# A change to a kernel

A Trainium2 kernel in raw Bass. Each change is traced through the code before it is run; then its result is given, and at the end why.

## The inputs

From the reference program:

~~~python
D_MODEL = 2048
BATCH = 1
SEQ = 512
DEPTH = 2
DEC_BATCH = 1
DEC_SEQ = 64
PAST_LEN = 512
CHUNK = 64
Q_BLOCK = 128
N_A_LAYERS = DEPTH // 2
N_B_LAYERS = DEPTH - N_A_LAYERS
FOX_HEADS = 16
FOX_HEAD_DIM = D_MODEL // FOX_HEADS
FOX_WIDTH = FOX_HEADS * FOX_HEAD_DIM
FOX_IN = 4 * FOX_WIDTH + FOX_HEADS
FOX_FORGET_BIAS = 3.0
MLA_HEADS = 16
Q_LORA_RANK = 512
KV_LORA_RANK = 512
QK_NOPE_DIM = 128
QK_ROPE_DIM = 64
V_HEAD_DIM = 128
MLA_WIDTH = MLA_HEADS * V_HEAD_DIM
MLA_IN = Q_LORA_RANK + MLA_WIDTH
MLA_SCALE = (QK_NOPE_DIM + QK_ROPE_DIM) ** -0.5
FOX_SCALE = FOX_HEAD_DIM ** -0.5
ROPE_THETA = 10000.0
NORM_EPS = 1e-6
NEG_INF = -1e30
kernel_name = 'yoco_fox_mla_streaming_encoder'
~~~

The reference program's inputs, by name, type and shape:

~~~text
x_prompt: float32 [1, 512, 2048]
x_sample: float32 [1, 64, 2048]
cache_fox_k: float32 [1, 1, 512, 16, 128]
cache_fox_v: float32 [1, 1, 512, 16, 128]
cache_fox_logf: float32 [1, 1, 512, 16]
cache_mla_ckv: float32 [1, 512, 512]
cache_mla_krope: float32 [1, 512, 64]
fox_norm_g: float32 [1, 2048]
fox_w_in: float32 [1, 2048, 8208]
fox_b_f: float32 [1, 16]
fox_q_norm_g: float32 [1, 128]
fox_k_norm_g: float32 [1, 128]
fox_w_out: float32 [1, 2048, 2048]
kv_norm_g: float32 [2048]
mla_w_dkv: float32 [2048, 576]
mla_ckv_norm_g: float32 [512]
mla_krope_norm_g: float32 [64]
mla_w_ukv: float32 [512, 16, 256]
mla_knope_norm_g: float32 [128]
mla_norm_g: float32 [1, 2048]
mla_w_in: float32 [1, 2048, 2560]
mla_qa_norm_g: float32 [1, 512]
mla_w_uq: float32 [1, 512, 16, 192]
mla_qnope_norm_g: float32 [1, 128]
mla_qrope_norm_g: float32 [1, 64]
mla_w_out: float32 [1, 2048, 2048]
~~~

## The kernel

This version passes the check below. Parts that the changes do not touch are left out, as marked.

~~~python
from contextlib import ExitStack
import numpy as np
import concourse.bass as bass
from concourse import mybir
F32 = mybir.dt.float32
F32R = mybir.dt.float32r
BF16 = mybir.dt.bfloat16
ALU = mybir.AluOpType
ACT = mybir.ActivationFunctionType
AX = mybir.AxisListType
P = 128
D_MODEL, SEQ, NEW, PAST = 2048, 512, 64, 512
HEADS, HD = 16, 128
LAT, ROPE = 512, 64
CHUNK = 64
EPS = 1e-6
FOX_SCALE = float(HD) ** -0.5
# ... lines 18 to 23 stand in the diff
KT = D_MODEL // P
# ... lines 25 to 27 left out
TIME = SEQ + PAST + NEW
SAMP = PAST + NEW
BR = HD + ROPE
class Sig:
    def __init__(self, sem, per=1, unit=1, credit=0):
        self.sem, self.per, self.unit, self.credit = sem, per, unit, credit
    def grant(self, eng):
        eng.sem_inc(self.sem, self.credit * self.unit)
    def wait(self, eng, step, k):
        v = (step * self.per + k + self.credit) * self.unit
        if not isinstance(v, int) or v > 0:
            eng.wait_ge(self.sem, v)
# ... lines 40 to 43 left out
        return eng.matmul(out, x, ident, start=True, stop=True)
# ... lines 45 to 55 left out
        self.base = (nc.sbuf_base + 63) // 64 * 64
        self.limit = nc.sbuf_usable_end
        self.X = self.base
        self.Y = self.X + 73728
        self.W = self.Y + 40960
        self.bank = [ctx.enter_context(nc.psum_tensor(f"bank{b}", [P, 512], F32)) for b in range(8)]
# ... lines 62 to 68 left out
        def place(name, shape, dt=F32):
            t = self.at(name, shape, dt, cur[0])
            cur[0] += (int(np.prod(shape[1:])) * (2 if dt == BF16 else 4) + 63) // 64 * 64
            return t
        place.cur = cur
        return place
    def sem(self, name, per=1, unit=1, credit=0):
        handle = self.nc.alloc_semaphore(name)
        self.used.append(handle)
        return Sig(handle, per, unit, credit)
# ... lines 79 to 89 left out
    def __init__(self, c, tag, src, steps_, units, kk, n, raw, act, gain, place, slots=2):
        self.slots = slots
        self.c, self.src, self.steps, self.units, self.kk, self.n, self.raws = c, src, steps_, units, kk, n, raw
        self.hi, self.lo, self.smp = act
# ... lines 94 to 109 left out
        raw, hi = self.raw[u % self.raws], self.whi[u % self.slots]
# ... lines 111 to 119 left out
        raw, hi, lo = self.raw[u % self.raws], self.whi[u % self.slots], self.wlo[u % self.slots]
# ... lines 121 to 147 left out
def three(hi_a, lo_a, hi_b, lo_b):
    return [(hi_a, hi_b), (hi_a, lo_b), (lo_a, hi_b)]
class Transposer:
    def __init__(self, c, tag, src, act, ident, kt, banks=(0, 1, 2, 3), smp_banks=(4, 5)):
        self.banks, self.smp_banks = banks, smp_banks
        self.c, self.src, self.ident, self.kt = c, src, ident, kt
        self.hi, self.lo, self.smp = act
# ... lines 155 to 157 left out
    def jobs(self):
# ... lines 159 to 163 left out
        full = []
# ... lines 165 to 187 left out
    def act(self, eng):
        for i, b, ks, s, _ in self.jobs():
            src, hi, lo = self.views(b, ks, s)
            eng.wait_ge(self.turned.sem, i + 1)
            eng.activation(hi, src, ACT.Copy).then_inc(self.hi_out.sem, 1)
    def dve(self, eng):
        for i, b, ks, s, _ in self.jobs():
            src, hi, lo = self.views(b, ks, s)
            eng.wait_ge(self.hi_out.sem, i + 1)
            eng.tensor_tensor(lo, src, hi.bitcast(F32), ALU.subtract).then_inc(self.lo_out.sem, 1)
def block_a(c, K):
    nc, d = c.nc, c.dram
    place = c.packer(c.W)
# ... lines 201 to 210 left out
    lf = place("a_lf", [HEADS, TIME])
# ... lines 212 to 224 stand in the diff
            sp.dma_start(K.ident[:], d["ident"]).then_inc(consts.sem, 16)
            for t in range(TT):
                sp.dma_start(x[0:rows(t), t, :], d["x"][0:rows(t), t, :]).then_inc(x_in[t].sem, 16)
            for dst, name in K.loads:
# ... lines 229 to 238 stand in the diff
            pool.memset(ss[:], 1.0).then_inc(zero.sem, 1)
# ... lines 240 to 247 stand in the diff
            pool.wait_ge(r0.sem, 1)
            pool.tensor_tensor(rstd[:], ss[:], half[:], ALU.pow).then_inc(r1.sem, 1)
        @block.scalar
        def _(act_):
            act_.wait_ge(zero.sem, 1)
            for t in range(TT):
# ... lines 254 to 256 left out
                act_.activation(junk[0:rows(t), :], x[0:rows(t), t, :], ACT.Square,
# ... lines 258 to 266 stand in the diff
            T.act(act_)
# ... lines 268 to 271 left out
            act_.activation(fbs[:, 1, :], c.bank[7][32:32 + HEADS, 0:NEW], ACT.Copy).then_inc(f_mv.sem, 1)
# ... lines 273 to 285 stand in the diff
            dve.wait_ge(r1.sem, 1)
            for t in range(TT):
                dve.tensor_scalar(x[0:rows(t), t, :], x[0:rows(t), t, :], rstd[0:rows(t), t:t + 1], None,
                                  ALU.mult).then_inc(xh.sem, 1)
# ... lines 290 to 302 left out
            dve.wait_ge(f_sum.sem, 4)
# ... lines 304 to 325 stand in the diff
            pe.wait_ge(xh.sem, TT)
# ... lines 327 to 337 left out
            pe.wait_ge(logs.sem, 2)
            for t in range(TT):
                n, a = rows(t), (t * P if t < SM else SEQ + PAST)
                op = pe.transpose(c.bank[0][0:n, t * HEADS:(t + 1) * HEADS], lf[:, a:a + n], K.ident[0:HEADS, 0:HEADS])
# ... lines 342 to 367 stand in the diff
class FoxHead:
    NAMES = ["new_qk", "q", "k", "s3", "s2", "s1", "s0", "sa", "sb", "p0", "p1", "p2", "p3", "pn", "g", "o", "on",
             "ont"]
    SLOTS = [7, 8, 9, 12, 14, 16, 18, 20, 21, 25, 26, 27, 28, 29, 30, 32, 34, 37]
    SPLITS = ["cache_k", "new_qk", "q", "k", "p0", "p1", "p2", "p3", "pn"]
    def __init__(self, c, K, place):
        self.c, self.K = c, K
# ... lines 375 to 387 left out
        self.pn = place("b_pn", [NEW, SAMP])
# ... lines 389 to 393 left out
        self.on = place("b_on", [NEW, HD])
        self.gate = place("b_gate", [P, TT, HD])
# ... lines 396 to 402 stand in the diff
        self.took_lo = s("b_took_lo")
        self.took_smp = s("b_took_smp")
# ... lines 405 to 411 stand in the diff
        self.hi_done = s("b_hi_done", len(self.SPLITS))
        self.ck_lo = s("b_ck_lo")
        self.new_max = s("b_new_max", 2)
        self.negmax = s("b_negmax", TT)
# ... lines 416 to 419 left out
        self.zero = s("b_zero")
# ... lines 421 to 426 left out
    def wait_ready(self, eng, g, name):
        b, k = self._nth(name)
        self.ready[b].wait(eng, g, k)
# ... lines 430 to 439 left out
    def split_views(self, name):
# ... lines 441 to 452 left out
        if name[0] == "p":
            j = int(name[1])
            hi, lo = self.pt[j]
# ... lines 456 to 464 left out
        for src, hi, lo in self.split_views(name):
# ... lines 466 to 473 left out
        for src, hi, lo in self.split_views(name):
# ... lines 475 to 506 left out
    def act_exp(self, eng, g, name):
        b = self.bank(name)
        if name in ("sa", "sb"):
# ... lines 510 to 521 stand in the diff
        self.release(eng.activation(self.gt[:], self.bank("g")[:, :], ACT.Copy), "g")
    def act_new_out_lo(self, eng, g):
        self.wait_ready(eng, g, "on")
        src = self.bank("on")[NEW:2 * NEW, 0:256].rearrange("p (a d) -> p a d", a=2)
        eng.activation(self.on_lo[:], src, ACT.Copy).then_inc(self.on_moved.sem, 1)
    def act_new_out(self, eng, g, dst):
        self.wait_ready(eng, g, "ont")
        self.release(eng.activation(dst[:, g, SEQ:], self.bank("ont")[:, 0:NEW], ACT.Copy), "ont")
    def dve_sums(self, eng, g):
# ... lines 531 to 536 left out
        eng.tensor_scalar(self.ss[:], self.ss[:], 1.0 / HD, EPS, ALU.mult, ALU.add).then_inc(self.var.sem, 1)
# ... lines 538 to 552 left out
    def dve_gate(self, eng, g):
        self.tanh.wait(eng, g, 1)
        for n, t in ((P, slice(0, NT)), (NEW, slice(SM, TT))):
            y = self.gate[0:n, t, :]
            op = eng.scalar_tensor_tensor(y, y, 1.0, self.raw[0:n, t, 3, :], ALU.add, ALU.mult)
# ... lines 558 to 573 stand in the diff
        self.inv.wait(eng, g, 1)
        eng.reciprocal(self.ri[:], self.rs[:]).then_inc(self.inv.sem, 1)
# ... lines 576 to 585 left out
    def dve_new_out(self, eng, g):
        self.on_moved.wait(eng, g, 1)
        src = self.bank("on")[0:NEW, 0:256].rearrange("p (a d) -> p a d", a=2)
        self.release(eng.tensor_tensor(self.on_sum[:], src, self.on_lo[:], ALU.add), "on")
        self.wait_out_of(eng, g, "on")
        eng.tensor_tensor(self.on[:], self.on_sum[:, 0, :], self.on_sum[:, 1, :], ALU.add).then_inc(self.on_added.sem, 1)
        self.on_added.wait(eng, g, 1)
        eng.tensor_tensor(self.on[:], self.on[:], self.gate[0:NEW, SM, :], ALU.mult).then_inc(self.on_added.sem, 2)
    def pe_job(self, eng, g, name):
        K, b = self.K, self.bank(name)
# ... lines 596 to 600 left out
        elif name in ("q", "k"):
            for t in range(NT):
                op = eng.transpose(b[:, t * P:(t + 1) * P], self.raw[:, t, "qk".index(name), :], K.ident[:, :])
        elif name in ("s0", "s1", "s2", "s3"):
            i = int(name[1])
# ... lines 606 to 629 stand in the diff
                n = rows(t)
                op = turn(eng, b[0:n, t * NEW:(t + 1) * NEW], self.pn[:, t * P:t * P + n], K.ident[0:NEW, 0:NEW], t == 0)
        elif name[0] == "p":
            j = int(name[1])
            self.wait_out_of(eng, g, "s0")
# ... lines 635 to 659 left out
def block_b(c, K, proj):
    nc, d = c.nc, c.dram
    place = c.packer(c.W)
    act = K.act
    G = Gemm(c, "b", d["w_fox"], HEADS, KT // UK, UK, 512, RAW_FOX, act, K.g_fox, place)
    H = FoxHead(c, K, place)
# ... lines 666 to 669 left out
    zero = H.zero
    with nc.Block() as block:
        @block.sync
        def _(sp):
            def body(h, last, g):
# ... lines 675 to 688 left out
                if h is not None:
                    if g is not None:
                        H.ck_lo.wait(sp, g, 1)
# ... lines 692 to 697 stand in the diff
# ... lines 698 to 706 left out
        def _(pool):
            pool.tensor_scalar(K.gq[:], K.gq[:], FOX_SCALE, None, ALU.mult).then_inc(zero.sem, 1)
            pool.memset(H.ss[:], 1.0).then_inc(zero.sem, 1)
            pool.memset(H.rs[:], 1.0).then_inc(zero.sem, 1)
            pool.memset(H.half[:], -0.5).then_inc(zero.sem, 1)
# ... lines 712 to 724 stand in the diff
# ... lines 725 to 855 left out
        place = c.packer(base)
# ... lines 857 to 868 left out
        hi, _, smp = self.act
# ... lines 870 to 874 left out
        hi, lo, smp = self.act
# ... lines 876 to 887 left out
        c, G, F, res, tmp = self.c, self.G, self.finish, self.res, self.tmp
# ... lines 889 to 968 left out
class FinishC:
    def __init__(self, c, K, tag, place, rows_out):
        self.c, self.K, self.rows_out = c, K, rows_out
# ... lines 972 to 978 left out
        self.init, self.total = c.sem("c_init"), c.sem("c_total")
# ... lines 980 to 989 left out
        K = self.K
# ... lines 991 to 1003 left out
    def act_step(self, act_, n):
        if n == 0:
            act_.wait_ge(self.init.sem, 2)
        for t in range(TT):
# ... lines 1008 to 1010 left out
            act_.activation(self.sq[0:rows(t), t, :], self.x1[0:rows(t), t, n * 512:(n + 1) * 512], ACT.Square,
                            accum_out=self.ss4[0:rows(t), t, n:n + 1]).then_inc(self.squared.sem, 1)
# ... lines 1013 to 1041 left out
class Shared:
    def __init__(self, c):
        y = c.packer(c.Y)
        self.c = (y("c_hi", [P, LT, SEQ], F32R), y("c_lo", [P, LT, SEQ], F32R), y("c_smp", [P, LT, 2 * NEW], F32R))
        self.pc = (y("pc_hi", [P, LT, PAST], F32R), y("pc_lo", [P, LT, PAST], F32R))
        self.g_ckv = y("g_ckv", [P, LAT])
        self.cos, self.sin = y("cos", [P, 2, TT, ROPE // 2]), y("sin", [P, 2, TT, ROPE // 2])
# ... lines 1049 to 1055 stand in the diff
def rotate(eng, dst, x, cos, sin, tmp, wait_tmp, sig):
    H = ROPE // 2
# ... lines 1058 to 1064 left out
def block_d(c, K, S):
    nc, d = c.nc, c.dram
    place = c.packer(S.base)
# ... lines 1068 to 1073 left out
    kr = place("d_kr", [P, TT, ROPE])
    rt = place("d_rt", [P, 4, TT, ROPE // 2])
    lat_lo = place("d_lo", [NEW, 512])
    pkr = place("d_pkr", [ROPE, PAST])
# ... lines 1078 to 1084 left out
    init, loads = s("d_init"), s("d_loads", unit=16)
    took, took_lo, took_smp = s("d_took", NT), s("d_took_lo"), s("d_took_smp")
    added = s("d_added")
    sqd, sums, var, rst = s("d_sqd"), s("d_sums"), s("d_var", 2), s("d_rst")
    normed, scaled_kr, prods, kr_done = s("d_normed"), s("d_scaled_kr"), s("d_prods"), s("d_kr_done")
    out = s("d_out", unit=16)
    past_hi, past_lo = s("d_past_hi"), s("d_past_lo")
    kr_t, kr_hi, kr_lo = s("d_kr_t"), s("d_kr_hi"), s("d_kr_lo")
# ... lines 1093 to 1102 left out
    with nc.Block() as block:
        @block.sync
        def _(sp):
# ... lines 1106 to 1112 left out
            for i, G, n, u in flat:
# ... lines 1114 to 1116 left out
                if i == 2 and u == 4:
# ... lines 1118 to 1121 left out
                    sp.dma_start(d["out_kr"][:, 0:NT, :], kr[:, 0:NT, :]).then_inc(out.sem, 16)
                    sp.dma_start(d["out_kr"][0:NEW, SM, :], kr[0:NEW, SM, :]).then_inc(out.sem, 16)
# ... lines 1124 to 1127 left out
        @block.gpsimd
# ... lines 1129 to 1135 stand in the diff
                    rst.wait(pool, 0, 1)
                pool.tensor_scalar(ss[:, 0:TT], ss[:, 0:TT], 1.0 / LAT, EPS, ALU.mult, ALU.add).then_inc(var.sem, 1)
                pool.tensor_scalar(ss[:, TT:], ss[:, TT:], 1.0 / ROPE, EPS, ALU.mult, ALU.add).then_inc(var.sem, 1)
                var.wait(pool, g, 2)
                pool.tensor_tensor(rstd[:], ss[:], half[:], ALU.pow).then_inc(rst.sem, 1)
        @block.scalar
        def _(act_):
            act_.wait_ge(init.sem, 2)
            Gd.make_hi(act_, 0, 0)
            for i, G, n, u in flat:
                if (i, u) != (0, 0) and u:
                    G.make_hi(act_, n, u)
                if i in (2, 3) and u == 1:
# ... lines 1149 to 1151 left out
                    w = LAT + ROPE if g == 0 else LAT
                    act_.activation(sq[:, :, 0:w], raw[:, :, 0:w], ACT.Square).then_inc(sqd.sem, 1)
# ... lines 1154 to 1165 stand in the diff
                    if i + 1 < len(order):
                        order[i + 1][0].make_hi(act_, order[i + 1][1], 0)
                    if i <= 2:
                        a, w = (i * 288, 288) if i < 2 else (0, LAT)
                        if i == 2:
                            act_.wait_ge(out.sem, 64)
                            act_.wait_ge(kr_lo.sem, 1)
                        for t in range(NT):
                            G.done.wait(act_, n, t + 1)
                            act_.activation(raw[:, t, a:a + w], c.bank[t][:, 0:w], ACT.Copy,
                                            scale=K.rstd1[:, t:t + 1]).then_inc(took.sem, 1)
                        G.used.wait(act_, n, U)
                        act_.activation(raw[0:NEW, SM, a:a + w], c.bank[SM][NEW:2 * NEW, 0:w], ACT.Copy).then_inc(took_lo.sem, 1)
                    else:
# ... lines 1180 to 1184 left out
                        for t in range(NT):
                            G.done.wait(act_, n, t + 1)
                            act_.activation(gate[:, t, :], c.bank[t][:, :], ACT.Tanh,
                                            scale=K.half_rstd1[:, t:t + 1]).then_inc(th.sem, 1)
# ... lines 1189 to 1193 left out
                        act_.activation(gate[0:NEW, SM, :], lat_lo[:], ACT.Tanh,
                                        scale=K.half_rstd1[0:NEW, SM:TT]).then_inc(th.sem, 1)
        @block.vector
        def _(dve):
            dve.wait_ge(init.sem, 2)
            Gd.make_lo(dve, 0, 0)
            for i, G, n, u in flat:
                if (i, u) != (0, 0) and u:
                    G.make_lo(dve, n, u)
                if i in (2, 3) and u == 2:
# ... lines 1204 to 1207 left out
                    dve.tensor_reduce(ss[:, 0:TT], sq[:, :, 0:LAT], AX.X, ALU.add).then_inc(sums.sem, 1)
                    rst.wait(dve, g, 1)
                    dve.wait_ge(loads.sem, 16 * n_loads)
# ... lines 1211 to 1217 left out
                if i == 2 and u == 3:
# ... lines 1219 to 1222 left out
                    dve.wait_ge(scaled_kr.sem, 1)
# ... lines 1224 to 1239 stand in the diff
                    if i + 1 < len(order):
                        order[i + 1][0].make_lo(dve, order[i + 1][1], 0)
                    if i <= 2:
# ... lines 1243 to 1247 left out
                        dve.tensor_scalar(x, x, K.rstd1[0:NEW, SM:TT], None, ALU.mult).then_inc(took_smp.sem, 1)
                    else:
                        g = i - 3
                        for t in range(NT):
                            th.wait(dve, g, t + 1)
                            y = gate[:, t, :]
                            dve.scalar_tensor_tensor(y, y, 1.0, c.bank[t][:, :], ALU.add,
                                                     ALU.mult).then_inc(gated.sem, 1)
# ... lines 1256 to 1288 left out
def block_e(c, K, S, gates_stored):
    nc, d = c.nc, c.dram
    place = c.packer(c.X)
# ... lines 1292 to 1304 left out
    init, took, took_lo, took_smp = s("e_init"), s("e_took", NT), s("e_took_lo"), s("e_took_smp")
    sqd, sums, var, rst = s("e_sqd"), s("e_sums"), s("e_var", 2), s("e_rst")
# ... lines 1307 to 1322 left out
    with nc.Block() as block:
# ... lines 1324 to 1412 left out
        def _(dve):
# ... lines 1414 to 1422 left out
            def scale(g, par):
# ... lines 1424 to 1464 left out
            run(pe, body)
# ... lines 1466 to 1472 stand in the diff
    KV = 2 * NT + 1
    def __init__(self, c, K, S, wplace, xplace):
        self.c, self.K, self.S = c, K, S
        place = wplace
# ... lines 1477 to 1482 left out
        self.ss, self.rstd, self.half = (place(f"f_{n}", [P, self.KV]) for n in ("ss", "rstd", "half"))
# ... lines 1484 to 1492 stand in the diff
        self.p = [place(f"f_p{i}", [P, (i + 1) * P]) for i in range(NT)]
        self.pn = place("f_pn", [NEW, SAMP])
# ... lines 1495 to 1499 left out
        self.on = place("f_on", [NEW, HD])
        self.gt = place("f_gt", [HD, SEQ])
        self.nm, self.rs, self.ri = place("f_nm", [P, TT]), place("f_rs", [P, TT]), place("f_ri", [P, TT])
        self.m2, self.r2 = place("f_m2", [NEW, 2]), place("f_r2", [NEW, 2])
# ... lines 1504 to 1511 left out
        self.sums, self.var, self.rst = s("f_sums", 2), s("f_var", 2), s("f_rst", 2)
# ... lines 1513 to 1516 left out
        self.new_max, self.negmax = s("f_new_max", 2), s("f_negmax", TT)
        self.inv, self.scaled = s("f_inv", 3), s("f_scaled")
# ... lines 1519 to 1524 stand in the diff
    def bank(self, name):
        return self.c.bank[5 + self.job(name)[0]]
    def wait_ready(self, eng, g, name):
        b, k = self.job(name)
        self.ready[b].wait(eng, g, k)
# ... lines 1530 to 1543 left out
    def release(self, op, name):
# ... lines 1545 to 1560 stand in the diff
                    (b[0:NEW, n:n + NEW], self.ptn[0:NEW, SM, 0, :], self.ptn[0:NEW, SM, 1, :])]
        j = int(name[1])
        hi, lo = self.pt[j]
        a = j * P - self.first[j]
        return [(b[:, j * P:], hi[:, a:], lo[:, a:])]
    def pe_tile(self, eng, h, tau):
        S, G = self.S, self.G
        whi, wlo = G.whi[0], G.wlo[0]
        bank = self.c.bank[tau // 2]
# ... lines 1570 to 1574 left out
        for k in range(LT):
            if tau < 2 * NT:
                hi, lo = (S.c[0], S.c[1]) if tau < NT else S.pc
# ... lines 1578 to 1587 left out
    def pe_job(self, eng, g, name):
        K, S, b = self.K, self.S, self.bank(name)
# ... lines 1590 to 1609 left out
        elif name in ("s0", "s1", "s2", "s3"):
            i = int(name[1])
            n = max(i + 1, 2) * P
# ... lines 1613 to 1627 stand in the diff
                op = turn(eng, b[0:n, t * NEW:(t + 1) * NEW], self.pn[:, t * P:t * P + n], I[0:NEW, 0:NEW], t == 0)
# ... lines 1629 to 1674 left out
    def act_exp(self, eng, g, name):
        b = self.bank(name)
        if name in ("sa", "sb"):
            i = ("sa", "sb").index(name)
            self.negmax.wait(eng, g, TT)
            op = eng.activation(self.pn[:, i * 288:(i + 1) * 288], b[0:NEW, 0:288], ACT.Exp, bias=self.nm[0:NEW, SM:TT],
                                accum_out=self.r2[:, i:i + 1])
        else:
            i = int(name[1])
            self.negmax.wait(eng, g, NT - i)
            op = eng.activation(self.p[i][:], b[:, 0:(i + 1) * P], ACT.Exp, bias=self.nm[:, i:i + 1],
                                accum_out=self.rs[:, i:i + 1])
# ... lines 1687 to 1706 left out
    def dve_job(self, eng, g, name, dst):
        b = self.bank(name)
        if name in self.SPLITS:
            self.hi_done.wait(eng, g, self.SPLITS.index(name) + 1)
# ... lines 1711 to 1713 left out
        elif name in ("sa", "sb"):
            self.wait_ready(eng, g, name)
            i = ("sa", "sb").index(name)
            eng.tensor_reduce(self.m2[:, i:i + 1], b[0:NEW, 0:288], AX.X, ALU.max).then_inc(self.new_max.sem, 1)
            if i:
                self.new_max.wait(eng, g, 2)
                eng.tensor_reduce(self.nm[0:NEW, SM:TT], self.m2[:], AX.X, ALU.max, negate=True).then_inc(self.negmax.sem, 1)
# ... lines 1721 to 1726 stand in the diff
            self.wait_out_of(eng, g, "g")
            self.release(eng.tensor_tensor(dst[:, g, 0:SEQ], b[:, :], self.gt[:], ALU.mult), name)
        elif name == "on":
# ... lines 1730 to 1733 left out
            eng.tensor_tensor(self.on[:], self.on_sum[:, 0, :], self.on_sum[:, 1, :], ALU.add).then_inc(self.on_added.sem, 1)
            self.on_added.wait(eng, g, 1)
            eng.tensor_tensor(self.on[:], self.on[:], self.gate[0:NEW, SM, :], ALU.mult).then_inc(self.on_added.sem, 2)
    def dve_scale_gate(self, eng, g):
        self.wait_out_of(eng, g, "sb")
        eng.tensor_tensor(self.rs[0:NEW, SM:TT], self.r2[:, 0:1], self.r2[:, 1:2], ALU.add).then_inc(self.inv.sem, 1)
        self.inv.wait(eng, g, 1)
        eng.reciprocal(self.ri[:], self.rs[:]).then_inc(self.inv.sem, 1)
# ... lines 1742 to 1769 left out
    def dve_values(self, eng, h, b):
        self.v_hi.wait(eng, h, b + 1)
        if b < NT:
            src = self.c.bank[b][:, :].rearrange("p (t n) -> p t n", t=2)[:, :, HD:]
            hi, lo = self.v[:, 2 * b:2 * b + 2, 0, :], self.v[:, 2 * b:2 * b + 2, 1, :]
# ... lines 1775 to 1781 left out
    H = MlaHead(c, K, S, wplace, xplace)
# ... lines 1783 to 1913 left out
    place = c.packer(c.X + 36864)
    act = (place("g_ohi", [P, KT, SEQ], F32R), place("g_olo", [P, KT, SEQ], F32R), place("g_osmp", [P, KT, 2 * NEW], F32R))
    OutProj(c, K, "g", c.dram["w_out2"], o, act, c.dram["x1"], place.cur[0], FinishG, raw=4, lead=0).block()
def program(nc, dram):
    with ExitStack() as ctx:
        c = Core(nc, ctx, dram)
        K = Consts(c)
# ... lines 1921 to 1924 left out
        S = Shared(c)
# ... lines 1926 to 1934 left out
def lay_out(a):
# ... lines 1936 to 1966 left out
    pos = np.arange(TT * P, dtype=np.float32)
    pos[SEQ:] += PAST - SEQ
    inv = np.float32(THETA) ** (-np.arange(ROPE // 2, dtype=np.float32) / np.float32(ROPE // 2))
    ang = (pos[:, None] * inv[None, :]).astype(np.float32).reshape(TT, P, ROPE // 2).transpose(1, 0, 2)
    out["cos"], out["sin"] = (np.broadcast_to(f(ang)[:, None], (P, 2, TT, ROPE // 2)) for f in (np.cos, np.sin))
# ... lines 1972 to 1984 stand in the diff
# ... lines 1985 to 1990 left out
SCRATCH = {
# ... lines 1992 to 1997 stand in the diff
    return flat[:SEQ], flat[SEQ:SEQ + NEW]
def kernel(**inputs):
# ... lines 2000 to 2008 left out
    heads = lambda x: [h[None, None] for h in tokens(np.asarray(x).transpose(1, 2, 0, 3))]
# ... lines 2010 to 2014 left out
~~~

## The check

Each version is built for the chip and then run in the instruction-level simulator with its race detector on. The run must end, and the outputs must be finite and agree with the reference within bounds. A version can fail by a data race, a semaphore race, a deadlock, NaN or inf, wrong values, a read of memory that it has not written, or a refusal by the build. The simulator fills memory that was never written with NaN and refuses most reads of bytes that still belong to an earlier tile. The race detector takes semaphore waits and drains, with what follows from them, as order. Queue order serves between TensorE's matmuls and transposes, except in the row-tile case below; on another engine it does not order a compute instruction's write after an earlier compute instruction's read, whatever the distance. It also counts as data races, when nothing orders them, two engines on one PSUM bank and 32-partition quadrant, reads included; two matmuls from different row tiles of one tiling mode into one bank and quadrant; and two Pool instructions in which different Q7 cores both read or both write the same 16 partitions, the cores being counted from each operand's start partition. A wait on an engine's compute instruction covers its earlier compute instructions. Most reads of SBUF or PSUM bytes last written under another tensor's name are refused, padding included.

## Change 1, to the kernel above

~~~diff
--- before.py
+++ after.py
@@ -18,6 +18,7 @@
 MLA_SCALE = float(HD + ROPE) ** -0.5
 THETA = 10000.0
 MASKED = -1e30
+BIG = 3e38
 NT = SEQ // P
 TT = NT + 1
 SM = NT
@@ -212,13 +213,14 @@
     lft = place("a_lft", [P, TT, HEADS])
     one = place("a_one", [HEADS, TIME])
     F = place("a_F", [HEADS, TIME])
+    nF = place("a_nF", [HEADS, TIME])
     T = Transposer(c, "a", x, act, K.ident, KT)
     consts = c.sem("a_consts", unit=16)
     x_in = [c.sem(f"a_x_in{t}", unit=16) for t in range(TT)]
     sq, r0, r1, zero, xh = c.sem("a_sq"), c.sem("a_r0"), c.sem("a_r1"), c.sem("a_zero"), c.sem("a_xh")
     wf_hi, wf_lo, f_mm, f_mv, f_sum = c.sem("a_wf_hi"), c.sem("a_wf_lo"), c.sem("a_f_mm"), c.sem("a_f_mv"), c.sem("a_f_sum")
-    soft, logs, scan, f_hi, f_lo, f_t, f_tc, out = (c.sem(f"a_{n}") for n in
-        ("soft", "logs", "scan", "f_hi", "f_lo", "f_t", "f_tc", "out"))
+    soft, logs, scan, f_neg, f_t, f_tc, out = (c.sem(f"a_{n}") for n in
+        ("soft", "logs", "scan", "f_neg", "f_t", "f_tc", "out"))
     with nc.Block() as block:
         @block.sync
         def _(sp):
@@ -229,10 +231,12 @@
                 sp.dma_start(dst[:], d[name]).then_inc(consts.sem, 16)
             sp.dma_start(wf[:], d["w_f"]).then_inc(consts.sem, 16)
             sp.dma_start(lf[:, SEQ:SEQ + PAST], d["cache_logf"]).then_inc(consts.sem, 16)
+            sp.wait_ge(f_neg.sem, 1)
+            sp.dma_start(d["decay"], nF[:]).then_inc(out.sem, 16)
             sp.wait_ge(f_tc.sem, 1)
             sp.dma_start(d["out_logf"][:, 0:NT, :], lft[:, 0:NT, :]).then_inc(out.sem, 16)
             sp.dma_start(d["out_logf"][0:NEW, SM, :], lft[0:NEW, SM, :]).then_inc(out.sem, 16)
-            sp.wait_ge(out.sem, 32)
+            sp.wait_ge(out.sem, 48)
         n_const = 1 + len(K.loads) + 2
         @block.gpsimd
         def _(pool):
@@ -240,8 +244,6 @@
             pool.memset(half[:], -0.5).then_inc(zero.sem, 1)
             pool.memset(wfs[:].bitcast(F32), 0.0).then_inc(zero.sem, 1)
             pool.memset(one[:], 1.0).then_inc(zero.sem, 1)
-            pool.memset(K.A[:].bitcast(F32), 0.0).then_inc(zero.sem, 1)
-            pool.memset(K.B[:].bitcast(F32), 0.0).then_inc(zero.sem, 1)
             pool.wait_ge(sq.sem, TT)
             pool.wait_ge(zero.sem, 2)
             pool.tensor_scalar(ss[:], ss[:], 1.0 / D_MODEL, EPS, ALU.mult, ALU.add).then_inc(r0.sem, 1)
@@ -258,9 +260,6 @@
                                 accum_out=ss[0:rows(t), t:t + 1]).then_inc(sq.sem, 1)
             act_.wait_ge(consts.sem, 16 * n_const)
             act_.wait_ge(zero.sem, 3)
-            act_.activation(K.ident_b[:], K.ident[:], ACT.Copy).then_inc(soft.sem, 1)
-            act_.activation(K.mask_fox_b[:], K.mask_fox[:], ACT.Copy).then_inc(soft.sem, 1)
-            act_.activation(K.mask_mla_b[:], K.mask_mla[:], ACT.Copy).then_inc(soft.sem, 1)
             for k in range(KT):
                 op = act_.activation(wfs[:, k, 0:HEADS], wf[:, k, :], ACT.Copy, scale=K.g_fox[:, k:k + 1])
             op.then_inc(wf_hi.sem, 1)
@@ -273,13 +272,8 @@
             act_.activation(fbs[:, 2, :], c.bank[7][32:32 + HEADS, NEW:2 * NEW], ACT.Copy).then_inc(f_mv.sem, 1)
             act_.wait_ge(f_sum.sem, 6)
             act_.activation(e[:], e[:], ACT.Exp).then_inc(soft.sem, 1)
-            act_.wait_ge(soft.sem, 4)
+            act_.wait_ge(soft.sem, 1)
             act_.activation(e[:], e[:], ACT.Ln, bias=K.one_col[0:HEADS, :]).then_inc(soft.sem, 1)
-            act_.wait_ge(scan.sem, 2)
-            act_.wait_ge(zero.sem, 6)
-            act_.activation(K.B[0:HEADS, :], F[:], ACT.Copy).then_inc(f_hi.sem, 1)
-            act_.activation(K.A[64:64 + HEADS, 0:SEQ], F[:, 0:SEQ], ACT.Copy).then_inc(f_hi.sem, 1)
-            act_.activation(K.A[64:64 + HEADS, SEQ:SEQ + NEW], F[:, SEQ + PAST:TIME], ACT.Copy).then_inc(f_hi.sem, 1)
         @block.vector
         def _(dve):
             dve.memset(K.one_col[:], 1.0).then_inc(wf_lo.sem, 1)
@@ -304,22 +298,18 @@
             dve.tensor_scalar(z[:], z[:], K.b_f[:, 0:1], None, ALU.add).then_inc(f_sum.sem, 1)
             dve.wait_ge(f_sum.sem, 5)
             dve.scalar_tensor_tensor(e[:], z[:], -1.0, z[:], ALU.mult, ALU.min).then_inc(f_sum.sem, 1)
-            dve.wait_ge(soft.sem, 5)
+            dve.wait_ge(soft.sem, 2)
             dve.scalar_tensor_tensor(lf[:, 0:SEQ], z[:, 0:SEQ], 0.0, e[:, 0:SEQ], ALU.min, ALU.subtract).then_inc(logs.sem, 1)
             dve.scalar_tensor_tensor(lf[:, SEQ + PAST:], z[:, SEQ:], 0.0, e[:, SEQ:], ALU.min, ALU.subtract).then_inc(logs.sem, 1)
             dve.wait_ge(logs.sem, 2)
             dve.wait_ge(zero.sem, 4)
             dve.tensor_tensor_scan(F[:, 0:SEQ], one[:, 0:SEQ], lf[:, 0:SEQ], 0.0, ALU.mult, ALU.add).then_inc(scan.sem, 1)
             dve.tensor_tensor_scan(F[:, SEQ:], one[:, SEQ:], lf[:, SEQ:], 0.0, ALU.mult, ALU.add).then_inc(scan.sem, 1)
+            dve.wait_ge(scan.sem, 2)
+            dve.tensor_scalar(nF[:], F[:], -1.0, None, ALU.mult).then_inc(f_neg.sem, 1)
             dve.wait_ge(f_t.sem, 1)
             dve.tensor_copy(lft[:, 0:NT, :], c.bank[0][:, 0:NT * HEADS].rearrange("p (t h) -> p t h", t=NT))
             dve.tensor_copy(lft[0:NEW, SM, :], c.bank[0][0:NEW, NT * HEADS:TT * HEADS]).then_inc(f_tc.sem, 1)
-            dve.wait_ge(f_hi.sem, 3)
-            dve.tensor_tensor(K.B[32:32 + HEADS, :], F[:], K.B[0:HEADS, :].bitcast(F32), ALU.subtract).then_inc(f_lo.sem, 1)
-            dve.tensor_tensor(K.A[96:96 + HEADS, 0:SEQ], F[:, 0:SEQ], K.B[0:HEADS, 0:SEQ].bitcast(F32),
-                              ALU.subtract).then_inc(f_lo.sem, 1)
-            dve.tensor_tensor(K.A[96:96 + HEADS, SEQ:SEQ + NEW], F[:, SEQ + PAST:],
-                              K.B[0:HEADS, SEQ + PAST:].bitcast(F32), ALU.subtract).then_inc(f_lo.sem, 1)
         @block.tensor
         def _(pe):
             pe.wait_ge(consts.sem, 16 * n_const)
@@ -342,26 +332,22 @@
             op.then_inc(f_t.sem, 1)
 class Consts:
     def __init__(self, c):
-        self.base = (c.limit - 12544) // 64 * 64
+        self.base = (c.limit - 5504) // 64 * 64
         place = c.packer(self.base)
         self.c = c
         self.ident = place("ident", [P, P])
-        self.mask_fox, self.mask_mla = place("mask_fox", [P, P]), place("mask_mla", [P, P])
-        self.ident_b, self.mask_fox_b, self.mask_mla_b = (place(n, [P, P], BF16) for n in ("ident_b", "mask_fox_b", "mask_mla_b"))
+        self.mask_fox = place("mask_fox", [P, P])
         self.g_fox, self.g_kv, self.g_mla = (place(n, [P, KT]) for n in ("g_fox", "g_kv", "g_mla"))
         self.g_qa = place("g_qa", [P, LT])
         self.b_f = place("b_f", [HEADS, 1])
         self.one_col = place("one_col", [P, 1])
-        self.nsel, self.psel = place("nsel", [P, HEADS]), place("psel", [P, HEADS])
         self.gq, self.gk = place("gq", [P, P]), place("gk", [P, P])
         self.rstd1, self.half_rstd1 = place("rstd1", [P, TT]), place("half_rstd1", [P, TT])
-        self.A = place("decay_q", [P, SEQ + NEW], F32R)
-        self.B = place("decay_k", [P, TIME], F32R)
         self.end = place.cur[0]
         assert self.end <= c.limit, (self.end, c.limit)
-        self.loads = [(self.mask_fox, "mask_fox"), (self.mask_mla, "mask_mla"), (self.g_fox, "g_fox"),
+        self.loads = [(self.mask_fox, "mask_fox"), (self.g_fox, "g_fox"),
                       (self.g_kv, "g_kv"), (self.g_mla, "g_mla"), (self.g_qa, "g_qa"), (self.b_f, "b_f"),
-                      (self.nsel, "nsel"), (self.psel, "psel"), (self.gq, "g_q"), (self.gk, "g_k")]
+                      (self.gq, "g_q"), (self.gk, "g_k")]
         self.o_fox = c.at("o_fox", [HD, HEADS, SEQ + NEW], F32, c.Y)
         self.act = (c.at("x_hi", [P, KT, SEQ], F32R, c.X), c.at("x_lo", [P, KT, SEQ], F32R, c.X + 32768),
                     c.at("x_smp", [P, KT, 2 * NEW], F32R, c.X + 65536))
@@ -396,7 +382,11 @@
         self.gt = place("b_gt", [HD, SEQ])
         self.nm, self.rs, self.ri = place("b_nm", [P, TT]), place("b_rs", [P, TT]), place("b_ri", [P, TT])
         self.m2, self.r2 = place("b_m2", [NEW, 2]), place("b_r2", [NEW, 2])
+        self.decay = [place(f"b_decay{i}", [P, (i + 1) * P]) for i in range(NT)]
+        self.decay_new = place("b_decay_new", [NEW, SAMP])
+        self.mark = place("b_mark", [1, 6])
         s = c.sem
+        self.decay_in, self.decay_masked = s("b_decay_in", TT, 16), s("b_decay_masked", TT)
         self.ready = [s(f"b_ready{b}", 6) for b in range(3)]
         self.free = [s(f"b_free{b}", 6, credit=1) for b in range(3)]
         self.took = s("b_took", NT)
@@ -405,7 +395,6 @@
         self.sq = s("b_sq")
         self.sums = s("b_sums")
         self.var, self.rst = s("b_var"), s("b_rst")
-        self.sel = s("b_sel", 2)
         self.normed = s("b_normed")
         self.v_hi, self.v_lo = s("b_v_hi"), s("b_v_lo")
         self.tanh, self.gated, self.scaled = s("b_tanh"), s("b_gated"), s("b_scaled")
@@ -510,12 +499,12 @@
             i = ("sa", "sb").index(name)
             self.negmax.wait(eng, g, TT)
             op = eng.activation(self.pn[:, i * 288:(i + 1) * 288], b[0:NEW, 0:288], ACT.Exp, bias=self.nm[0:NEW, SM:TT],
-                                accum_out=self.r2[:, i:i + 1])
+                                scale=-1.0, accum_out=self.r2[:, i:i + 1])
         else:
             i = int(name[1])
             self.negmax.wait(eng, g, NT - i)
             op = eng.activation(self.p[i][:], b[:, 0:(i + 1) * P], ACT.Exp, bias=self.nm[:, i:i + 1],
-                                accum_out=self.rs[:, i:i + 1])
+                                scale=-1.0, accum_out=self.rs[:, i:i + 1])
         self.release(op, name)
     def act_gate(self, eng, g):
         self.wait_ready(eng, g, "g")
@@ -558,16 +547,23 @@
         op.then_inc(self.gated.sem, 1)
     def dve_max(self, eng, g, name):
         self.wait_ready(eng, g, name)
+        self.decay_masked.wait(eng, g, TT)
+        k = ("s0", "s1", "s2", "s3", "sa", "sb").index(name)
+        eng.memset(self.mark[:, k:k + 1], 0.0)
         b = self.bank(name)
         if name in ("sa", "sb"):
             i = ("sa", "sb").index(name)
-            eng.tensor_reduce(self.m2[:, i:i + 1], b[0:NEW, 0:288], AX.X, ALU.max).then_inc(self.new_max.sem, 1)
+            x = b[0:NEW, 0:288]
+            eng.tensor_tensor_reduce(x, x, self.decay_new[:, i * 288:(i + 1) * 288], -1.0, BIG, ALU.add, ALU.min,
+                                     accum_out=self.m2[:, i:i + 1]).then_inc(self.new_max.sem, 1)
             if i:
                 self.new_max.wait(eng, g, 2)
-                eng.tensor_reduce(self.nm[0:NEW, SM:TT], self.m2[:], AX.X, ALU.max, negate=True).then_inc(self.negmax.sem, 1)
+                eng.tensor_reduce(self.nm[0:NEW, SM:TT], self.m2[:], AX.X, ALU.min).then_inc(self.negmax.sem, 1)
         else:
             i = int(name[1])
-            eng.tensor_reduce(self.nm[:, i:i + 1], b[:, 0:(i + 1) * P], AX.X, ALU.max, negate=True).then_inc(self.negmax.sem, 1)
+            x = b[:, 0:(i + 1) * P]
+            eng.tensor_tensor_reduce(x, x, self.decay[i][:], -1.0, BIG, ALU.add, ALU.min,
+                                     accum_out=self.nm[:, i:i + 1]).then_inc(self.negmax.sem, 1)
     def dve_scale_gate(self, eng, g):
         self.wait_out_of(eng, g, "sb")
         eng.tensor_tensor(self.rs[0:NEW, SM:TT], self.r2[:, 0:1], self.r2[:, 1:2], ALU.add).then_inc(self.inv.sem, 1)
@@ -606,24 +602,16 @@
             n = max(i + 1, 2) * P
             self.wait_out_of(eng, g, "q")
             self.wait_out_of(eng, g, "k")
-            self.sel.wait(eng, g, 2)
             q = slice(i * P, (i + 1) * P)
             for m, (x, y) in enumerate(three(self.qhi, self.qlo, self.khi, self.klo)):
-                eng.matmul(b[:, 0:n], x[:, q], y[:, 0:n], start=(m == 0), stop=False)
-            eng.matmul(b[:, q], K.ident_b[:, :], K.mask_fox_b[:, :], start=False, stop=False, skip_group_check=True)
-            op = eng.matmul(b[:, 0:n], K.A[:, q], K.B[:, 0:n], start=False, stop=True)
+                op = eng.matmul(b[:, 0:n], x[:, q], y[:, 0:n], start=(m == 0), stop=(m == 2))
         elif name in ("sa", "sb"):
             i = ("sa", "sb").index(name)
             k = slice(i * 288, (i + 1) * 288)
             self.ck_lo.wait(eng, g, 1)
             self.wait_out_of(eng, g, "new_qk")
             for m, (x, y) in enumerate(three(self.nqhi, self.nqlo, self.nkhi, self.nklo)):
-                eng.matmul(b[0:NEW, 0:288], x[:, :], y[:, k], start=(m == 0), stop=False)
-            if i:
-                eng.matmul(b[0:NEW, 224:288], K.ident_b[0:NEW, 0:NEW], K.mask_fox_b[0:NEW, 0:NEW], start=False,
-                           stop=False, skip_group_check=True)
-            op = eng.matmul(b[0:NEW, 0:288], K.A[:, SEQ:SEQ + NEW], K.B[:, SEQ + i * 288:SEQ + (i + 1) * 288],
-                            start=False, stop=True)
+                op = eng.matmul(b[0:NEW, 0:288], x[:, :], y[:, k], start=(m == 0), stop=(m == 2))
         elif name == "pn":
             self.wait_out_of(eng, g, "sb")
             for t in range(TT):
@@ -692,6 +680,13 @@
                         H.v_lo.wait(sp, g, 1)
                     sp.dma_start(H.ck[:], d["cache_k"][h]).then_inc(H.ck_in.sem, 16)
                     sp.dma_start(H.cv[:], d["cache_v"][h]).then_inc(H.cv_in.sem, 16)
+                    if g is not None:
+                        H.negmax.wait(sp, g, TT)
+                    row = d["decay"][bass.ds(h, 1)] if not isinstance(h, int) else d["decay"][h:h + 1]
+                    for i in range(NT):
+                        n = (i + 1) * P
+                        sp.dma_start(H.decay[i][:], row[:, 0:n].broadcast_to([P, n])).then_inc(H.decay_in.sem, 16)
+                    sp.dma_start(H.decay_new[:], row[:, SEQ:].broadcast_to([NEW, SAMP])).then_inc(H.decay_in.sem, 16)
             for u in range(R):
                 G.load(sp, 0, u)
             body(0, False, None)
@@ -712,13 +707,12 @@
             for x in (H.ptn[:], H.v[:, SM, :, :], H.pt[NT - 1][0][:], H.pt[NT - 1][1][:]):
                 pool.memset(x.bitcast(F32), 0.0).then_inc(zero.sem, 1)
             def head(g):
-                if not isinstance(g, int) or g > 0:
-                    H.wait_ready(pool, g - 1, "sb")
-                H.rst.wait(pool, g, 0)
-                pool.tensor_copy(K.A[0:64, :], K.nsel[0:64, bass.ds(g, 1)].broadcast_to([64, SEQ + NEW])).then_inc(H.sel.sem, 1)
-                H.sel.wait(pool, g, 1)
-                pool.tensor_copy(K.B[64:P, :], K.psel[64:P, bass.ds(g, 1)].broadcast_to([64, TIME])).then_inc(H.sel.sem, 1)
-                H.sel.wait(pool, g, 2)
+                H.decay_in.wait(pool, g, TT)
+                for i in range(NT):
+                    x = H.decay[i][:, i * P:]
+                    pool.tensor_tensor(x, x, K.mask_fox[:], ALU.add).then_inc(H.decay_masked.sem, 1)
+                x = H.decay_new[:, PAST:]
+                pool.tensor_tensor(x, x, K.mask_fox[0:NEW, 0:NEW], ALU.add).then_inc(H.decay_masked.sem, 1)
                 H.var.wait(pool, g, 1)
                 pool.tensor_tensor(H.rstd[:], H.ss[:], H.half[:], ALU.pow).then_inc(H.rst.sem, 1)
             pool.wait_ge(zero.sem, 8)
@@ -1049,7 +1043,7 @@
         w = c.packer(max(c.W, y.cur[0]))
         self.gkr = w("g_kr", [P, ROPE])
         self.gqr, self.gkn, self.gqn = w("g_qr", [P, ROPE]), w("g_kn", [P, HD]), w("g_qn", [P, HD])
-        self.kr = (w("kr_hi", [ROPE, TIME], F32R), w("kr_lo", [ROPE, TIME], F32R))
+        self.kr = (w("kr_hi", [2 * ROPE, TIME], F32R), w("kr_lo", [2 * ROPE, TIME], F32R))
         self.f_base = w.cur[0]
         self.ql = (w("ql_hi", [P, LT, SEQ], F32R), w("ql_lo", [P, LT, SEQ], F32R), w("ql_smp", [P, LT, 2 * NEW], F32R))
         self.base = w.cur[0]
@@ -1129,7 +1123,8 @@
         def _(pool):
             pool.memset(raw[:, SM, :], 0.0).then_inc(init.sem, 1)
             pool.memset(half[:], -0.5).then_inc(init.sem, 1)
-            pool.wait_ge(init.sem, 2)
+            pool.memset(S.kr[1][:].bitcast(F32), 0.0).then_inc(init.sem, 1)
+            pool.wait_ge(init.sem, 3)
             for g in range(2):
                 sums.wait(pool, g, 1)
                 if g:
@@ -1154,12 +1149,15 @@
                 if i == 2 and u == 3:
                     act_.wait_ge(loads.sem, 16 * n_loads)
                     act_.activation(S.pc[0][:], pc[:], ACT.Copy)
-                    act_.activation(S.kr[0][:, SEQ:SEQ + PAST], pkr[:], ACT.Copy).then_inc(past_hi.sem, 1)
+                    act_.activation(S.kr[0][0:ROPE, SEQ:SEQ + PAST], pkr[:], ACT.Copy)
+                    act_.activation(S.kr[0][ROPE:, SEQ:SEQ + PAST], pkr[:], ACT.Copy).then_inc(past_hi.sem, 1)
                 if i == 2 and u == 6:
                     Tc.act(act_)
                     act_.wait_ge(kr_t.sem, 2)
-                    act_.activation(S.kr[0][:, 0:SEQ], c.bank[5][0:ROPE, 0:SEQ], ACT.Copy)
-                    act_.activation(S.kr[0][:, SEQ + PAST:], c.bank[6][0:ROPE, 0:NEW], ACT.Copy).then_inc(kr_hi.sem, 1)
+                    for r in (slice(0, ROPE), slice(ROPE, 2 * ROPE)):
+                        act_.activation(S.kr[0][r, 0:SEQ], c.bank[5][0:ROPE, 0:SEQ], ACT.Copy)
+                        op = act_.activation(S.kr[0][r, SEQ + PAST:], c.bank[6][0:ROPE, 0:NEW], ACT.Copy)
+                    op.then_inc(kr_hi.sem, 1)
                 if i == 3 and u == 6:
                     Tq.act(act_)
                 if u == U - 1:
@@ -1224,16 +1222,18 @@
                     rotate(dve, kr[:, :, :], raw[:, :, LAT:], S.cos[:, 0, :, :], S.sin[:, 0, :, :],
                            [rt[:, q, :, :] for q in range(4)], lambda e: e.wait_ge(prods.sem, 1), prods).then_inc(kr_done.sem, 1)
                 if i == 2 and u == 4:
+                    dve.wait_ge(init.sem, 3)
                     dve.wait_ge(past_hi.sem, 1)
                     dve.tensor_tensor(S.pc[1][:], pc[:], S.pc[0][:].bitcast(F32), ALU.subtract)
-                    dve.tensor_tensor(S.kr[1][:, SEQ:SEQ + PAST], pkr[:], S.kr[0][:, SEQ:SEQ + PAST].bitcast(F32),
+                    dve.tensor_tensor(S.kr[1][0:ROPE, SEQ:SEQ + PAST], pkr[:], S.kr[0][0:ROPE, SEQ:SEQ + PAST].bitcast(F32),
                                       ALU.subtract).then_inc(past_lo.sem, 1)
                 if i == 2 and u == 6:
                     Tc.dve(dve)
                     dve.wait_ge(kr_hi.sem, 1)
-                    dve.tensor_tensor(S.kr[1][:, 0:SEQ], c.bank[5][0:ROPE, 0:SEQ], S.kr[0][:, 0:SEQ].bitcast(F32), ALU.subtract)
-                    dve.tensor_tensor(S.kr[1][:, SEQ + PAST:], c.bank[6][0:ROPE, 0:NEW], S.kr[0][:, SEQ + PAST:].bitcast(F32),
-                                      ALU.subtract).then_inc(kr_lo.sem, 1)
+                    dve.tensor_tensor(S.kr[1][0:ROPE, 0:SEQ], c.bank[5][0:ROPE, 0:SEQ],
+                                      S.kr[0][0:ROPE, 0:SEQ].bitcast(F32), ALU.subtract)
+                    dve.tensor_tensor(S.kr[1][0:ROPE, SEQ + PAST:], c.bank[6][0:ROPE, 0:NEW],
+                                      S.kr[0][0:ROPE, SEQ + PAST:].bitcast(F32), ALU.subtract).then_inc(kr_lo.sem, 1)
                 if i == 3 and u == 6:
                     Tq.dve(dve)
                 if u == U - 1:
@@ -1466,7 +1466,7 @@
     return tail
 class MlaHead:
     ORDER = ["qn", "kp", "qr", "T0", "T1", "s3", "ka", "T2", "s2", "new", "T3", "s1", "s0", "T8", "sa", "sb", "T4",
-             "p3", "T5", "p2", "p1", "p0", "T6", "pn", "g", "T7", "on", "o", "ont"]
+             "p3", "T5", "pn", "p2", "p1", "T6", "on", "p0", "g", "T7", "ont", "o"]
     JOBS = [n for n in ORDER if n[0] != "T"]
     SPLITS = ["qn", "kp", "qr", "ka", "new", "p3", "p2", "p1", "p0", "pn"]
     HALF = [slice(0, NT), slice(NT, 2 * NT + 1)]
@@ -1484,9 +1484,9 @@
         self.q = place("f_q", [P, TT, BR])
         self.gate = place("f_gate", [P, TT, HD])
         self.qn = (place("f_qnhi", [HD, SEQ], F32R), place("f_qnlo", [HD, SEQ], F32R))
-        self.qr = (place("f_qrhi", [ROPE, SEQ], F32R), place("f_qrlo", [ROPE, SEQ], F32R))
+        self.qr = place("f_qr", [2 * ROPE, SEQ], F32R)
         self.nqn = (place("f_nqnhi", [HD, NEW], F32R), place("f_nqnlo", [HD, NEW], F32R))
-        self.nqr = (place("f_nqrhi", [ROPE, NEW], F32R), place("f_nqrlo", [ROPE, NEW], F32R))
+        self.nqr = place("f_nqr", [2 * ROPE, NEW], F32R)
         place = xplace
         self.kp = (place("f_kphi", [HD, SEQ], F32R), place("f_kplo", [HD, SEQ], F32R))
         self.kn = (place("f_knhi", [HD, SAMP], F32R), place("f_knlo", [HD, SAMP], F32R))
@@ -1519,6 +1519,7 @@
         self.on_moved, self.on_added = s("f_on_moved"), s("f_on_added", 3)
         self.q_in, self.g_in = s("f_q_in", 1, 16), s("f_g_in", 2, 16)
         self.zero = s("f_zero")
+        self.hidden = s("f_hidden", NT)
     def job(self, name):
         i = self.JOBS.index(name)
         return i % 3, i // 3 + 1
@@ -1545,16 +1546,18 @@
         op.then_inc(self.free[self.job(name)[0]].sem, 1)
     def split_views(self, name):
         b = self.bank(name)
-        full = {"qn": (self.qn, HD), "qr": (self.qr, ROPE), "kp": (self.kp, HD)}
+        if name == "qr":
+            return [(b[0:ROPE, :], self.qr[0:ROPE, :], self.qr[ROPE:, :])]
+        full = {"qn": self.qn, "kp": self.kp}
         if name in full:
-            (hi, lo), n = full[name]
-            return [(b[0:n, :], hi[:], lo[:])]
+            hi, lo = full[name]
+            return [(b[:, :], hi[:], lo[:])]
         if name == "ka":
             return [(b[:, :], self.kn[0][:, 0:PAST], self.kn[1][:, 0:PAST])]
         if name == "new":
             return [(b[:, 0:NEW], self.nqn[0][:], self.nqn[1][:]),
                     (b[:, NEW:2 * NEW], self.kn[0][:, PAST:], self.kn[1][:, PAST:]),
-                    (b[0:ROPE, 2 * NEW:3 * NEW], self.nqr[0][:], self.nqr[1][:])]
+                    (b[0:ROPE, 2 * NEW:3 * NEW], self.nqr[0:ROPE, :], self.nqr[ROPE:, :])]
         if name == "pn":
             n = NT * NEW
             return [(b[:, 0:n].rearrange("p (t q) -> p t q", t=NT), self.ptn[:, 0:NT, 0, :], self.ptn[:, 0:NT, 1, :]),
@@ -1613,15 +1616,15 @@
             q = slice(i * P, (i + 1) * P)
             for m, (x, y) in enumerate(three(*self.qn, *self.kp)):
                 eng.matmul(b[:, 0:n], x[:, q], y[:, 0:n], start=(m == 0), stop=False)
-            eng.matmul(b[:, q], K.ident_b[:, :], K.mask_mla_b[:, :], start=False, stop=False, skip_group_check=True)
-            for m, (x, y) in enumerate(three(*self.qr, *S.kr)):
-                op = eng.matmul(b[:, 0:n], x[:, q], y[:, 0:n], start=False, stop=(m == 2))
+            for m, y in enumerate(S.kr):
+                op = eng.matmul(b[:, 0:n], self.qr[:, q], y[:, 0:n], start=False, stop=(m == 1))
         elif name in ("sa", "sb"):
             i = ("sa", "sb").index(name)
             for m, (x, y) in enumerate(three(*self.nqn, *self.kn)):
                 eng.matmul(b[0:NEW, 0:288], x[:, :], y[:, i * 288:(i + 1) * 288], start=(m == 0), stop=False)
-            for m, (x, y) in enumerate(three(*self.nqr, *S.kr)):
-                op = eng.matmul(b[0:NEW, 0:288], x[:, :], y[:, SEQ + i * 288:SEQ + (i + 1) * 288], start=False, stop=(m == 2))
+            for m, y in enumerate(S.kr):
+                op = eng.matmul(b[0:NEW, 0:288], self.nqr[:, :], y[:, SEQ + i * 288:SEQ + (i + 1) * 288], start=False,
+                                stop=(m == 1))
         elif name == "pn":
             for t in range(TT):
                 n = rows(t)
@@ -1721,6 +1724,8 @@
         elif name[0] == "s":
             self.wait_ready(eng, g, name)
             i = int(name[1])
+            eng.memset(b[0:CHUNK, i * P + CHUNK:(i + 1) * P], MASKED).then_inc(self.hidden.sem, 1)
+            self.hidden.wait(eng, g, NT - i)
             eng.tensor_reduce(self.nm[:, i:i + 1], b[:, 0:(i + 1) * P], AX.X, ALU.max, negate=True).then_inc(self.negmax.sem, 1)
         elif name == "o":
             self.wait_ready(eng, g, name)
@@ -1972,13 +1977,6 @@
     r = np.arange(P)
     out["ident"] = np.eye(P, dtype=np.float32)
     out["mask_fox"] = np.where(r[None, :] > r[:, None], MASKED, 0.0).astype(np.float32)
-    out["mask_mla"] = np.where(r[None, :] // CHUNK > r[:, None] // CHUNK, MASKED, 0.0).astype(np.float32)
-    heads = np.arange(HEADS)
-    neg, pos = np.zeros((P, HEADS), np.float32), np.zeros((P, HEADS), np.float32)
-    neg[heads, heads] = neg[32 + heads, heads] = -1.0
-    pos = np.zeros((P, HEADS), np.float32)
-    pos[64 + heads, heads] = pos[96 + heads, heads] = 1.0
-    out["nsel"], out["psel"] = neg, pos
     return {n: np.ascontiguousarray(v) for n, v in out.items()}
 OUTS = {
     "out_logf": [P, TT, HEADS],
@@ -1992,6 +1990,7 @@
     "x1": [P, TT, D_MODEL],
     "gates": [P, TT, D_MODEL],
     "queries": [HEADS, P, TT, BR],
+    "decay": [HEADS, TIME],
 }
 def tokens(x):
     flat = np.moveaxis(x, 0, 1).reshape((TT * P,) + x.shape[2:])
~~~

### Trace

1. The hunks, in order.
 - `BIG = 3e38` is added.
 - Block a: `nF` [16, 1088] is new; `f_hi`/`f_lo` become `f_neg`; `nF` goes to DRAM `decay`; the final `out` wait rises from 32 to 48; memsets and fills of `K.A`/`K.B` and the bf16 copies go; `soft` waits become 1 and 2.
 - Consts: 12544 becomes 5504 bytes; mask_mla, bf16 tiles, nsel/psel, A and B go.
 - FoxHead: `decay[i]`, `decay_new`, `mark`, `decay_in`, `decay_masked` are added, `sel` goes; the exps take `scale=-1.0`; `dve_max` uses `tensor_tensor_reduce` in place on the score bank; mask and decay matmuls go.
 - Block b: SP loads decay rows after a `negmax` wait; Pool masks them.
 - Shared/block d: `S.kr` becomes 128 partitions; there is a third `init` increment; hi rows are duplicated and lo rows padded with zero.
 - MlaHead: `ORDER` is permuted after p3; `qr`/`nqr` are stacked; `hidden` is added, with a DVE memset mask in PSUM; two rope matmuls replace three.
 - `lay_out` drops four arrays; the scratch list gains `decay`.

2. Block a counts. `soft` now gets only Exp (1) and Ln (2), matching `act_.wait_ge(soft.sem, 1)` and `dve.wait_ge(soft.sem, 2)`. `zero` gets ss, half, wfs, one: 4, and the largest printed wait is 4. `out` receives 16 for decay and 32 for the logf stores: 48. `n_const` uses `len(K.loads)`, so dropping three loads adjusts it. DVE waits `scan` 2 before `nF`, and SP waits `f_neg` 1 before reading it. All agree.

3. Is Consts large enough? 512 + 512 + 3·64 + 64 + 64 + 64 + 1024 + 128 = 2560 bytes against 5504. It fits. Block b gains 512+1024+1536+2048+2304+64 = 7488 bytes and Consts releases 7040, a net 448; the block total cannot be formed from the printed lines.

4. Is the fox arithmetic the same? The old bias was F_q − F_k; F_q is constant per query row and cancels in softmax. The new op leaves x = −(s − F_k + mask) and accumulates its minimum, which is minus the maximum. Exp then evaluates exp(−x + nm), equal to exp(score − max). Masked entries are 1e30 and give 0. For the new tokens `nF[SEQ:]` has 576 columns, split 288 + 288, and the mask covers columns 512 to 575. This matches the removed matmul at 224:288 of the second half.

5. Is the in-place PSUM write ordered? `dve_max` waits `ready` from PE first; ACT waits `negmax` at NT − i, or TT for sa and sb. For s3 the count is 1, for s0 it is 4. The sb minimum waits `new_max` 2, which covers both `m2` columns. Only one input is in PSUM, which the Trainium skill's PSUM page permits, and the output is fp32. `mark` is a single-partition write that nothing printed reads.

6. Decay reload. For head 0, five DMAs give 80, and `H.decay_in.wait(pool, 0, 5)` asks 80. Pool increments `decay_masked` 4 + 1 = 5, and DVE waits TT = 5. For a later head SP waits `negmax` TT of the previous head, which follows the last DVE read; that DVE read followed Pool's masking. So write-after-read and write-after-write are both closed. Whether the extra SP wait stalls weight loads depends on lines 675 to 688, left out. Pool's five ops start at partition 0 on separate tiles, so each core keeps its own partitions.

7. Stacked rope operands. With qr = [hi; lo], kr0 = [hi; hi], kr1 = [lo; 0], the two products give hi·hi + lo·hi and hi·lo: the former three. Who writes kr0 rows 64 to 127? Columns 512:1024 come from the second `pkr` copy, 0:512 and 1024: from the loop over `r`. kr1 rows 64 to 127 come from the Pool memset; DVE waits `init` 3 before overwriting rows 0 to 63. `op.then_inc(kr_hi.sem, 1)` sits on ACT's last copy, so it covers the earlier ones. This closes.

8. MLA mask. DVE writes −1e30 to rows 0:64, columns iP+64:(i+1)P, equal to the old chunk mask. `hidden` reaches 1 at s3 and 4 at s0, and the wait asks NT − i = 1 … 4. It follows `wait_ready`, so PE has finished the bank.

9. The new `ORDER`. With T entries removed, JOBS is qn 0, kp 1, qr 2, s3 3, ka 4, s2 5, new 6, s1 7, s0 8, sa 9, sb 10, p3 11, pn 12, p2 13, p1 14, on 15, p0 16, g 17, ont 18, o 19. `return i % 3, i // 3 + 1` puts pn and on in bank slot 0 (k = 5 and 6), and p2 and p0 in slot 1. The count is still 20, so the per-slot totals are still 7, 7, 6.

10. Do the split counts follow that order? `SPLITS` is unchanged context: `["qn", "kp", "qr", "ka", "new", "p3", "p2", "p1", "p0", "pn"]`. DVE waits `self.hi_done.wait(eng, g, self.SPLITS.index(name) + 1)`. For pn that is 10. In the old order pn was the tenth split, so 10 meant its own hi part. Now it is the seventh: qn, kp, qr, ka, new, p3 give 6 and pn gives 7.

11. Can `hi_done` reach 10 while pn waits, in head 0? The missing three are the hi parts of p2, p1 and p0. p0's hi part needs PE to produce p0, job 16. On PE, `on` is job 15 and precedes it. `on` occupies slot 0, whose previous tenant is pn, so PE must wait for pn's release, and `on` also consumes pn's split halves in `ptn`.

12. Could pn be released without that DVE step? The lo part subtracts hi from the PSUM source, so the bank must stay until DVE has read it. The exact release line (1711 to 1713) is left out, but the lo subtraction is a DVE job behind the wait for 10. The lo half that `on` multiplies does not exist earlier.

13. Could another DVE order help? If DVE did p2 and p1 before pn, slot 1 would free for p0, yet PE still meets `on` first. The cycle is: DVE pn waits for ACT's p0 hi; ACT p0 waits for PE p0; PE p0 stands behind PE `on`; PE `on` waits for DVE pn. With DVE in job order there is a second loop, since p0 reuses slot 1 and needs p2's lo. Could `hi_done` count more than one per split? The passing constants require exactly ten per head, one per name, so no.

14. Weighing. Blocks a to e show no printed fault; the riskiest parts there are the in-place reduce (closed by `negmax`) and the net 448 bytes of block b. The mismatch between `ORDER` and `SPLITS` is certain on every schedule in the first MLA head, and it stops DVE, ACT and PE. A read by p2 of a hi part not yet written (its count 7 is met by pn) would come only later and is never reached. The forecast is a hang in the MLA block.

Verdict before the run: it deadlocks (chance of passing: 5 in 100).

### Result

The version deadlocked.

~~~text
DeadlockException: Deadlock detected!
simulate(): machine quiescent with 10 timeline(s) still parked — deadlock:
  Core 0: PE waits for ACT, ACT waits for PE.
  The program has branches, so an instruction said to be still to come may never run.
  Core 0: PE is stuck at I-10912 (FusedRegOps, just before kernel.py:1645): f_free0 (Sem253) is 5 and must be >= 6. ACT I-8039 (Activation, kernel.py:1688) adds 1 on each pass of its loop, and ACT is stuck in that loop at I-8100; 20 more instructions would add to it.
  Core 0: ACT is stuck at I-8100 (Activation, kernel.py:1674): f_ready0 (Sem250) is 5 and must be >= 6. PE I-8798 (Matmult, kernel.py:46) adds 1 on each pass of its loop, and PE is stuck in that loop at I-10912; 20 more instructions would add to it.
  Core 0: SP is stuck at I-10887 (FusedRegOps, just before kernel.py:1803): f_ready0 (Sem250) is 5 and must be >= 7. PE I-8798 (Matmult, kernel.py:46) adds 1 on each pass of its loop, and PE is stuck in that loop at I-10912; 20 more instructions would add to it.
  Core 0: DVE is stuck at I-8438 (TensorTensor, kernel.py:1715): f_hi_done (Sem110) is 9 and must be >
~~~

## Trying a fix

Steps 10 to 13 found it: `f_hi_done` is 9, DVE's bound is cut off but is 10 for pn, and `f_free0` 5 parks PE before `on`. `SPLITS` must follow the new `ORDER`, keeping that reorder; pn then needs 7 and p2, p1, p0 need 8 to 10.

~~~diff
--- before.py
+++ after.py
@@ -1469,5 +1469,5 @@
              "p3", "T5", "pn", "p2", "p1", "T6", "on", "p0", "g", "T7", "ont", "o"]
     JOBS = [n for n in ORDER if n[0] != "T"]
-    SPLITS = ["qn", "kp", "qr", "ka", "new", "p3", "p2", "p1", "p0", "pn"]
+    SPLITS = ["qn", "kp", "qr", "ka", "new", "p3", "pn", "p2", "p1", "p0"]
     HALF = [slice(0, NT), slice(NT, 2 * NT + 1)]
     KV = 2 * NT + 1
~~~

With `SPLITS` in job order, pn's wait is met by its own hi part, so DVE can release slot 0, PE can run `on`, and p0 follows. The total of ten per head and all space stay the same. The remaining risk is a left-out line that relied on the old order, such as SP's wait at 1803, likely for `ont`, which no longer ends the head, or the place of `dve_scale_gate` before `on`. A pass is more likely than not. Chance of passing: 72 in 100.

The patched version passed the check.

The pass confirms the cause, and with no left-out line changed; the patched version was not run on a chip. The patch cures the fault: the reorder stays, no wait is added and nothing is given up. The same line also realigns p2, p1 and p0. The forecast guessed at left-out lines for SP's wait and `dve_scale_gate`; neither failed the check.

## Why change 1 failed

The deciding rule is in the code: a wait count taken from a position, as in `self.SPLITS.index(name) + 1`, must reach at least the item's own place in production order, unless an earlier wait already covers the item for the waiting engine, and must not include an increment that itself needs the waiter to pass. Before the change the splits of `ORDER` stood in the order of `SPLITS`, with `pn` last in both. A chip would hang too (not run): the Trainium skill's page on debugging hangs lists an unsatisfiable set of semaphore waits as a cause.

The trace in hindsight. The forecast before the run was right. Steps 9 to 13 decided it, and they hold. In step 1 the "four arrays" of `lay_out` hold only if the helper `heads` is counted; three entries leave `out`: `mask_mla`, `nsel` and `psel`. The recount holds: slots of 7, 7 and 6 jobs, Consts 2560 bytes, block b growth 7488 bytes, net 448.

Steps 11 and 12 rested in part on left-out lines for `ptn` use and the release; the parked DVE TensorTensor supports them. The report's head line pairs PE with ACT because it names an ACT instruction that adds to `f_free0`; the release that is missing is that of `pn`, behind DVE's wait. ACT is parked at `on`, slot 0's sixth job, one job before `p0`. The step 6 doubt over SP's extra wait did not show as a failure: the patched version keeps that wait and passes, though its speed was not timed. The early read by `p2` in step 14 does not follow if DVE takes the jobs in order: its wait for 7 would stand behind `pn`'s wait for 10, which covers all ten hi parts. The lines that give DVE's order are left out.

To carry over. When a change permutes a job order, check every other list whose index is used as a semaphore count. Compare each item's index with its new place in production order. A count that is too low can be met before the item is produced; one that is too high waits for later items, and deadlocks if any of their increments depends on the waiter, here through its bank slot.
